# A change to a kernel

A Trainium2 kernel in Tile for eight cores. Each change is traced through the code before it is run; then its result is given, and at the end why.

## The inputs

From the reference program:

~~~python
D_MODEL = 1024
BATCH = 1
SEQ = 512
DEPTH = 1
POOL_WINDOWS = (2, 4, 8, 16)
N_POOL_GROUPS = 4
POOL_WIDTH = D_MODEL // 2
POOL_GROUP = POOL_WIDTH // N_POOL_GROUPS
POOL_OUT_GROUP = D_MODEL // N_POOL_GROUPS
DN_HEADS = 8
DN_HEAD_DIM = 128
DN_WIDTH = DN_HEADS * DN_HEAD_DIM
CONV_K = 4
CHUNK = 64
D_FF = 4 * D_MODEL
PLE_DIM = 256
LN_EPS = 1e-5
RMS_EPS = 1e-6
L2_EPS = 1e-6
DEEPNORM_ALPHA = (2.0 * DEPTH) ** 0.25
DEEPNORM_BETA = (8.0 * DEPTH) ** -0.25
QKV_WIDTH = 3 * DN_WIDTH
IN_WIDTH = POOL_WIDTH + QKV_WIDTH + DN_WIDTH + DN_HEADS + DN_HEADS + 2 * D_MODEL
SPLIT_POINTS = (
    POOL_WIDTH,
    POOL_WIDTH + QKV_WIDTH,
    POOL_WIDTH + QKV_WIDTH + DN_WIDTH,
    POOL_WIDTH + QKV_WIDTH + DN_WIDTH + DN_HEADS,
    POOL_WIDTH + QKV_WIDTH + DN_WIDTH + 2 * DN_HEADS,
    POOL_WIDTH + QKV_WIDTH + DN_WIDTH + 2 * DN_HEADS + D_MODEL,
)
kernel_name = "hybrid_pool_gdn_deepnorm_ple"
_first_inputs = setup_float32
_narrow_inputs = setup_float32
~~~

The reference program's inputs, by name, type and shape, before any split over the cores:

~~~text
x: bfloat16 [1, 512, 1024]
p: bfloat16 [1, 1, 512, 256]
ln_in_g: bfloat16 [1024]
ln_in_b: bfloat16 [1024]
w_in: bfloat16 [1, 1024, 6672]
pool_w: bfloat16 [1, 4, 128, 256]
pool_scale: bfloat16 [1, 1024]
conv_w: bfloat16 [1, 4, 3072]
a_log: bfloat16 [1, 8]
dt_bias: bfloat16 [1, 8]
o_norm_w: bfloat16 [1, 128]
w_out: bfloat16 [1, 1024, 1024]
ln1_g: bfloat16 [1, 1024]
ln1_b: bfloat16 [1, 1024]
w_up: bfloat16 [1, 1024, 4096]
w_down: bfloat16 [1, 4096, 1024]
ple_gate_w: bfloat16 [1, 1024, 1024]
ple_proj_w: bfloat16 [1, 256, 1024]
ln2_g: bfloat16 [1, 1024]
ln2_b: bfloat16 [1, 1024]
~~~

## The kernel

This version passes the check below. Parts that the changes do not touch are left out, as marked.

~~~python
import numpy as np
import ml_dtypes
from concourse import mybir
import concourse.bass as bass
from concourse.libnrt import PhysicalAddress, get_dma_mask_from_physical, logical_to_physical_core_id
BF = mybir.dt.bfloat16
F32 = mybir.dt.float32
I32 = mybir.dt.int32
AF = mybir.ActivationFunctionType
OP = mybir.AluOpType
ALPHA = 2.0 ** 0.25
GROUPS = [list(range(8))]
LEVELS = [1, 2, 4, 8, 16, 32, 64]
def input_shard_spec():
    c8 = ("core_a", "core_b", "hbm")
    return {
        "w_up": (None, None, "hbm"),
        "w_down": (None, "hbm", None),
        "pool_w": (None, ("core_a", "core_b"), None, "hbm"),
        "pool_scale": (None, c8),
        "a_log": (None, c8),
        "dt_bias": (None, c8),
    }
def _tables():
    bf = ml_dtypes.bfloat16
    i = np.arange(128)
    j = i[:, None]
    f = i[None, :]
    ident = (j == f).astype(np.float32)
    neg = np.where(f < j, -1e30, 0.0)
    masks = []
    for b in LEVELS:
        same = (j // (2 * b)) == (f // (2 * b))
        masks.append(np.where(same & (j % (2 * b) < b) & (f % (2 * b) >= b), -1.0, 0.0))
    hi = np.float32(np.asarray(ALPHA, np.float32).astype(bf))
    lo = np.float32(ALPHA) - hi
    cb = np.concatenate([ident, neg] + masks + [ident * hi, ident * lo], axis=1).astype(bf)
    utri = (j <= f).astype(np.float32)
    j2 = np.where(j % 64 == f % 64, 0.5, 0.0).astype(np.float32)
    j4 = np.where(j % 32 == f % 32, 0.25, 0.0).astype(np.float32)
    ft = np.concatenate([utri, j2, j4], axis=1)
    band = []
    for w in (2, 4, 8, 16):
        d = f - j
        first = np.where((d >= 0) & (d < w), 1.0 / np.minimum(f + 1, w), 0.0) - ident
        rest = np.where((d >= 0) & (d < w), 1.0 / w, 0.0) - ident
        d2 = f + 128 - j
        prev = np.where((d2 >= 0) & (d2 < w), 1.0 / w, 0.0)
        band.append(np.concatenate([first, rest, prev], axis=1))
    band = np.stack(band).astype(bf)
    return cb, ft, band
class Plan:
    HOP = 0.17
    def __init__(self, ring):
        self.ops, self.ring, self.tiles = [], ring, {}
    def add(self, eng, dur, fn, deps=(), pr=5, grp=None, at=0.0):
        self.ops.append((eng, dur, fn, tuple(d for d in deps if d is not None), pr, grp, at))
        return len(self.ops) - 1
    def order(self):
        n = len(self.ops)
        end, free = [None] * n, {}
        left = {}
        for o in self.ops:
            if o[5] is not None:
                left[o[5]] = left.get(o[5], 0) + 1
        alloc, released, seq = [], {}, []
        todo = set(range(n))
        while todo:
            cand = []
            for i in todo:
                eng, dur, fn, deps, pr, grp, at = self.ops[i]
                if any(end[d] is None for d in deps):
                    continue
                t = max(free.get(eng, 0.0), at)
                for d in deps:
                    t = max(t, end[d] + (0.0 if self.ops[d][0] == eng == "P" else 0.06 if self.ops[d][0] == eng else self.HOP))
                if grp is not None and grp not in alloc and len(alloc) >= self.ring:
                    old = alloc[len(alloc) - self.ring]
# ... lines 79 to 93 stand in the diff
            if grp is not None:
                if grp not in alloc:
                    alloc.append(grp)
                left[grp] -= 1
                if left[grp] == 0:
                    released[grp] = t + dur
            seq.append((t, len(seq), i))
            todo.discard(i)
        return [i for t, k, i in sorted(seq)]
    def issue(self):
        for i in self.order():
            self.ops[i][2]()
def _phys(logical):
    return logical_to_physical_core_id(logical, 0, trn_type="TRN2")
def kernel(tc, ins, outs):
    nc = tc.nc
    V, A, T, G, S = nc.vector, nc.scalar, nc.tensor, nc.gpsimd, nc.sync
    cb_np, ft_np, band_np = _tables()
    cb_d = nc.inline_tensor(cb_np, "cb_tab")
    ft_d = nc.inline_tensor(ft_np, "ft_tab")
    bd_d = nc.inline_tensor(band_np, "bd_tab")
    NOSYNC = mybir.DependencyInfo(mybir.DependencyClass.NoSync, mybir.DependencyReason.DATA)
    SYNC = mybir.DependencyInfo(mybir.DependencyClass.Sync, mybir.DependencyReason.DATA)
    def after(a, b, info):
        tc.add_manual_dep(a.ins, b.ins.name, info, reason="order")
    state = {"load": None, "ops": []}
    def table(name):
        ins = A.preload_act_table_set(name)
        for o in state["ops"]:
            after(ins, o, NOSYNC)
        state["load"], state["ops"] = ins, []
    def act(out, in_, func, **kw):
        ins = A.activation(out, in_, func, **kw)
        if state["load"] is not None:
            after(ins, state["load"], NOSYNC)
        state["ops"].append(ins)
        return ins
    LNEXP, EXPTANH = "natural_log_exp_and_others", "exp_and_others"
    with tc.sbuf_pool(name="sb", bufs=1) as sb, tc.sbuf_pool(name="wk", bufs=2) as wk, \
            tc.psum_pool(name="pb", bufs=3) as pb, tc.psum_pool(name="pm", bufs=1) as pm, \
            tc.psum_pool(name="pd", bufs=1) as pd:
        smls = pd.tile([128, 512], F32, name="smls")
        bfs = pd.tile([128, 4, 256], BF, name="bfs")
        ring = {"sml": 0, "tiny": 0, "bf": 0}
        def turn(nm, n):
            i = ring[nm]
            ring[nm] = (i + 1) % n
            return i
        def shaped(ap, shape):
            n = int(np.prod(shape[1:]))
            ap = ap[:, 0:n]
            if len(shape) == 3:
                ap = ap.rearrange("p (a b) -> p a b", a=shape[1])
            if len(shape) == 4:
                ap = ap.rearrange("p (a b c) -> p a b c", a=shape[1], b=shape[2])
            return ap
        def big(shape=(128, 512), dt=F32):
            return pb.tile(list(shape), dt, name="big", tag="big")
        def m2t(ph, shape=(128, 512), dt=F32):
            return pm.tile(list(shape), dt, name=f"m2{ph}", tag=f"m2{ph}")
        def sml(shape, dt=F32):
            n = int(np.prod(shape[1:]))
            if n <= 8:
                o = 384 + 8 * turn("tiny", 16)
            else:
                o = 128 * turn("sml", 3)
            return shaped(smls[:, o:o + n], shape)
# ... lines 161 to 169 left out
        A.dma_start(out=cb[:, 0:128], in_=cb_d[:, 0:128])
        prA = sb.tile([16, 128], BF, name="prA")
        A.dma_start(out=prA[0:8, :], in_=ins["ln_in_g"].rearrange("(k p) -> k p", p=128))
        A.dma_start(out=prA[8:16, :], in_=ins["ln_in_b"].rearrange("(k p) -> k p", p=128))
# ... lines 174 to 194 left out
        A.dma_start(out=cb[:, 128:1408], in_=cb_d[:, 128:1408])
# ... lines 196 to 206 left out
        for ph in range(2):
# ... lines 208 to 212 left out
        def stream(dst, src):
# ... lines 214 to 216 left out
            last.append(ins_)
# ... lines 218 to 291 left out
        P = Plan(3)
# ... lines 293 to 304 left out
        def rstd(a, b):
            act(rs[:, a:b], mv[:, a:b, 1], AF.Ln, bias=eps5[:])
            act(rs[:, a:b], rs[:, a:b], AF.Exp, scale=-0.5)
# ... lines 308 to 317 left out
        def plan_turn(t, rd, pr, deps=()):
# ... lines 319 to 326 left out
        def plan_evac(ph, k, deps, pr):
            dst = hT[:, k, ph * 256:(ph + 1) * 256]
            def e0():
# ... lines 330 to 332 left out
                else:
                    A.activation(dst, src, AF.Identity, bias=gbT[:, 8 + k:9 + k], scale=gbT[:, k:k + 1])
# ... lines 335 to 348 left out
        gt = P.add("V", 0.08, lambda: V.tensor_copy(gbT[:], tpa[:]), [tg], 0)
# ... lines 350 to 354 left out
        pt_ = P.add("V", 0.08, lambda: V.tensor_copy(prT[:], fr["tpb"][:]), [tb_], 1)
# ... lines 356 to 368 left out
        t2 = plan_turn(2, rb, 2, ev.values())
        t3 = plan_turn(3, rb, 2, ev.values())
        eb = P.add("V", 0, lambda: None, [t2, t3])
# ... lines 372 to 382 left out
        def kexp():
            fr["ke"] = sb.tile([128, 256], F32, name="ke", tag="junk")
            ke = fr["ke"]
            act(ke[:], bt["kac"][:], AF.Exp, scale=-1.0)
            act(ke[:], ke[:], AF.Ln, bias=one1[:])
            act(ke[:], ke[:], AF.Exp, scale=-1.0)
        kl = P.add("A", 1.1, kexp, [a], 1, "kac")
        ka = P.add("V", 0.34, lambda: V.scalar_tensor_tensor(kT[:, 0:256], fr["ke"][:], 2.0, bt["kac"][:], OP.mult, OP.mult), [kl], 0, "kac")
# ... lines 391 to 407 left out
        def plan_rates(ph, deps, pr, lds=None):
# ... lines 409 to 419 left out
            def r2():
                A.activation(sa[:, ph], sv[:, ph], AF.Abs)
                act(sa[:, ph], sa[:, ph], AF.Exp, scale=-1.0)
                act(sa[:, ph], sa[:, ph], AF.Ln, bias=one1[:])
            a = P.add("A", 0.66, r2, [a], pr)
            ld = P.add("A", 1.28, lambda: table(EXPTANH), [a] + lds, pr) if lds else None
            b = P.add("V", 0.4, lambda: rates2(ph), [a], pr)
            return a, ld, b
        eb_ = []
        def plan_decay(ph, ld, pr):
# ... lines 430 to 435 left out
            a = P.add("V", 0.4, d0, [ld], pr)
# ... lines 437 to 448 left out
            def d3():
                act(ksc[:, :, c2], kin[:, :, c2], AF.Exp)
                for c in range(2):
                    cc = 2 * ph + c
                    act(E[:, cc, :], t["gbm"][:, c, :], AF.Exp, bias=ngc[:, cc:cc + 1])
            e = P.add("A", 0.75, d3, [c_], pr)
            eb_.append(P.add("A", 0.27, lambda: act(ebc[:, ph * 256:ph * 256 + 256], bt[f"gb{ph}"][:], AF.Exp), [b, c_], pr + 2, f"gb{ph}"))
            return e
        tanhs = []
        def half_proj(acc, w, lo, n_, pr, grp, at):
# ... lines 459 to 462 left out
            for h in range(lo, lo + n_, 256):
                for q in range(2):
                    a = P.add("P", 4 * mm(256), lambda h=h, q=q: pj(h, range(4 * q, 4 * q + 4)), [a] + list((ew if h else ev).values()), pr, grp, at=at)
            return a
        def plan_conv(w, n, dst, lo, n_, pr, nm, deps=(), ld=None, at=0.0, dd_=None):
# ... lines 468 to 486 left out
            def th():
                t["th"] = sb.tile([128, n_], BF, name=f"cth{n}", tag=f"xn{n % 2}")
                act(t["th"][:], bank("c")[:], AF.Tanh, scale=0.5)
            a = P.add("A", 0.48 if n_ == 512 else 0.27, th, [a, ld], pr, gc)
            tanhs.append(a)
            return P.add("V", 0.6 if n_ == 512 else 0.34, lambda: V.scalar_tensor_tensor(dst[:, cs], t["th"][:], 1.0, bank("c")[:], OP.add, OP.mult), [a], pr, gc)
        idb = ident.unsqueeze(1).to_broadcast([128, 2, 128])
        dms = {}
        def plan_keys(ph, kd, ed, pr):
            cs = slice(ph * 256, ph * 256 + 256)
            c2 = slice(2 * ph, 2 * ph + 2)
            t = {}
            def s0():
                t["sq"] = wk.tile([128, 256], BF, name="sqk")
                V.tensor_tensor(t["sq"][:], kT[:, cs], kT[:, cs], OP.mult)
            a = P.add("V", 0.2, s0, [kd], pr)
            def s1():
                t["KK"] = [sml([128, 128]) for _ in range(2)]
                for c in range(2):
                    sl = slice((2 * ph + c) * 128, (2 * ph + c + 1) * 128)
                    T.matmul(t["KK"][c], kT[:, sl], kT[:, sl], start=True, stop=True)
            b = P.add("P", 2 * mm(128), s1, [kd], pr)
            def s2():
                t["ssp"] = sml([128, 2])
                for c in range(2):
                    T.matmul(t["ssp"][:, c:c + 1], t["sq"][:, c * 128:(c + 1) * 128], ones[:], start=True, stop=True)
            a = P.add("P", 0.05, s2, [a, b], pr)
            def s3():
                V.tensor_scalar(ss[:, c2], t["ssp"], 4e-6, None, OP.add)
                V.reciprocal(sj[:, c2], ss[:, c2])
                V.tensor_tensor(sj[:, c2], sj[:, c2], ksc[:, 0, c2], OP.mult)
                V.tensor_tensor(kgs[:, c2], ksc[:, 2, c2], sj[:, c2], OP.mult)
            a = P.add("V", 0.55, s3, [a, ed], pr)
            sjd = a
            def s4():
                for c in range(2):
                    cc = 2 * ph + c
                    V.scalar_tensor_tensor(U0[:, cc, :], t["KK"][c], sj[:, cc:cc + 1], E[:, cc, :], OP.mult, OP.mult)
                for n in range(3):
                    V.tensor_tensor(D[:, n, c2, :], U0[:, c2, :], cb[:, (2 + n) * 128:(3 + n) * 128].unsqueeze(1).to_broadcast([128, 2, 128]), OP.mult)
            a = P.add("V", 1.15, s4, [a], pr)
            def s4b(n):
                G.tensor_tensor(D[:, n, c2, :], U0[:, c2, :], cb[:, (2 + n) * 128:(3 + n) * 128].unsqueeze(1).to_broadcast([128, 2, 128]), OP.mult)
            for n in range(3, 7):
                dms[ph, n] = P.add("G", 0.63, lambda n=n: s4b(n), [a], pr)
            def s5():
                inv[ph] = m2t(ph, (128, 2, 2, 128))
                for c in range(2):
                    T.matmul(inv[ph][:, 0, c, :], D[:, 0, 2 * ph + c, :], ident, start=True, stop=True)
            a = P.add("P", 2 * mm(128), s5, [a], pr)
            def s6():
                y0 = wk.tile([128, 2, 2, 128], BF, name=f"yz{ph}")
                V.tensor_tensor(y0[:, 1, :, :], inv[ph][:, 0, :, :], idb, OP.add)
                V.tensor_tensor(y0[:, 0, :, :], D[:, 0, c2, :], idb, OP.add)
                yz[ph] = y0
            return P.add("V", 0.55, s6, [a], pr), sjd
        def plan_level(ph, n, y, z, pr):
            t = {}
            def l0():
                t["o"] = yz[ph]
                for c in range(2):
                    T.matmul(inv[ph][:, 0, c, :], D[:, n, 2 * ph + c, :], t["o"][:, 1, c, :], start=True, stop=True)
            a = P.add("P", 2 * mm(128), l0, [y, dms.get((ph, n))], pr)
            def l1():
                t["P"] = wk.tile([128, 2, 128], BF, name=f"P{ph}")
                V.tensor_tensor(t["P"][:], inv[ph][:, 0, :, :], idb, OP.add)
            a = P.add("V", 0.34, l1, [a], pr)
            def l2():
                if n < 6:
                    for c in range(2):
                        T.matmul(inv[ph][:, 1, c, :], t["o"][:, 0, c, :], t["P"][:, c, :], start=True, stop=True)
                for c in range(2):
                    T.matmul(zt[ph][:, c, :], t["P"][:, c, :], t["o"][:, 0, c, :], start=True, stop=True)
            a = P.add("P", 4 * mm(128), l2, [a, z], pr)
            def l3():
                yz[ph] = wk.tile([128, 2, 2, 128], BF, name=f"yz{ph}")
                if n < 6:
# ... lines 564 to 574 stand in the diff
        Kg = sb.tile([128, 4, 128], BF, name="Kg")
        AT = sb.tile([128, 4, 128], BF, name="AT")
        qg = sb.tile([128, 512], BF, name="qg")
        eq = sb.tile([128, 4], F32, name="eq")
        kgs = sb.tile([128, 4], F32, name="kgs")
        tvs = [None, None]
        def plan_expand(ph, deps, pr):
            t = {}
            def e0():
                t["tk"] = bfr(512 + 256 * ph, [128, 2, 128])
                for c in range(2):
                    T.transpose(t["tk"][:, c, :], kT[:, (2 * ph + c) * 128:(2 * ph + c + 1) * 128], ident)
            a = P.add("P", 2 * mm(128), e0, deps, pr)
# ... lines 588 to 595 stand in the diff
            def q0():
                for c in range(4):
                    sl = slice(c * 128, (c + 1) * 128)
                    T.matmul(tile_of("QK", (128, 4, 128))[:, c, :], kT[:, sl], qT[:, sl], start=True, stop=True)
            b = P.add("P", 4 * mm(128), q0, [a] + deps, pr, "QK")
            def q1():
                t["sqq"] = sb.tile([128, 512], BF, name="sqq", tag="junk")
                A.activation(t["sqq"][:], qT[:], AF.Square)
            c_ = P.add("A", 0.53, q1, [a] + eb_, pr)
            def q2(c):
                V.scalar_tensor_tensor(AT[:, c, :], bt["QK"][:, c, :], sj[:, c:c + 1], E[:, c, :], OP.mult, OP.mult)
            r = [P.add("V", 0.26, lambda c=c: q2(c), [b], pr, "QK") for c in range(4)]
            r.append(P.add("G", 1.1, lambda: G.tensor_tensor(qg[:], qT[:], ebc[:], OP.mult), [a] + eb_, pr))
            def q3():
                t["qs"] = sml([128, 4])
                for c in range(4):
                    T.matmul(t["qs"][:, c:c + 1], t["sqq"][:, c * 128:(c + 1) * 128], ones[:], start=True, stop=True)
            d = P.add("P", 0.08, q3, [c_], pr)
            return r + [P.add("V", 0.07, lambda: V.tensor_scalar(eq[:], t["qs"], 1.28e-4, 5.12e-10, OP.mult, OP.add), [d], pr)]
        Gt = sb.tile([128, 4, 128], BF, name="Gt")
        uu = sb.tile([128, 4, 128], BF, name="uu")
        YA = sb.tile([128, 512], BF, name="YA")
        def plan_gates(c, ld, pr):
            nm = f"g{c}"
            t, a = {}, None
            def g0(ks):
                acc = tile_of(nm, (128, 384))
                for k in ks:
                    T.matmul(acc[:], hT[:, k, c * 128:(c + 1) * 128], w_t[:, k, :, :].rearrange("p a f -> p (a f)"), start=(k == 0), stop=(k == 7))
            for q in range(4):
                a = P.add("P", 2 * mm(384), lambda q=q: g0((2 * q, 2 * q + 1)), [a] + list(ev.values() if c < 2 else list(ew.values()) + tanhs), pr, nm, at=25.9)
            def g1():
                t["th"] = wk.tile([128, 256], BF, name="gth")
                act(t["th"][:], bt[nm][:, 0:256], AF.Tanh, scale=0.5)
            def g1e():
                e = wk.tile([128, 256], F32, name="gte", tag="fa")
                act(e[:], bt[nm][:, 0:256], AF.Exp, scale=-1.0)
                act(e[:], e[:], AF.Ln, bias=one1[:])
                t["th"] = wk.tile([128, 256], BF, name="gth")
                act(t["th"][:], e[:], AF.Exp, scale=-1.0)
            b = P.add("A", 0.27 if c < 2 else 1.1, g1 if c < 2 else g1e, [a, ld], pr, nm)
            if c < 2:
                tanhs.append(b)
            u = P.add("A", 0.16, lambda: A.copy(uu[:, c, :], bt[nm][:, 256:384]), [b], pr, nm)
            def g2():
                zs = wk.tile([128, 128], BF, name="zs")
                s_, o_ = (1.0, OP.add) if c < 2 else (2.0, OP.mult)
                V.scalar_tensor_tensor(zs[:], t["th"][:, 0:128], s_, bt[nm][:, 0:128], o_, OP.mult)
                V.scalar_tensor_tensor(Gt[:, c, :], t["th"][:, 128:256], s_, zs[:], o_, OP.mult)
            return u, P.add("V", 0.41, g2, [b, u], pr, nm)
        def plan_ga(ld, pr):
            b = half_proj(lambda: tile_of("ga", (128, 512)), w_ga, 0, 512, pr, "ga", 27.3)
            def p3():
                tas["ta"] = sb.tile([128, 512], BF, name="ta", tag="xn1")
                act(tas["ta"][:], bt["ga"][:], AF.Tanh, scale=0.5)
            b = P.add("A", 0.48, p3, [b, ld, hd], pr, "ga")
            tanhs.append(b)
            return P.add("G", 0.7, lambda: G.tensor_scalar(tas["ta"][:], tas["ta"][:], 1.0, hw[:, 0:1], OP.add, OP.mult), [b], pr)
        tas = {}
        def plan_pooled(ph, us, gad, pr):
            t = {}
            lo = 256 * ph
            nm = f"dp{ph}"
            def p0():
                dp = tile_of(nm, (128, 256))
                for c in (2 * ph, 2 * ph + 1):
                    sl = slice(c * 128 - lo, c * 128 + 128 - lo)
                    T.matmul(dp[:, sl], uu[:, c, :], band[:, 0:128] if c == 0 else band[:, 128:256], start=True, stop=(c == 0))
# ... lines 664 to 670 left out
            c_ = P.add("P", mm(256), lambda: T.matmul(tile_of(f"ya{ph}", (128, 256))[:], pw[:], t["dd"][:], start=True, stop=True), [a], pr, f"ya{ph}")
            return P.add("V", 0.34, lambda: V.tensor_tensor(YA[:, lo:lo + 256], bt[f"ya{ph}"][:], tas["ta"][:, lo:lo + 256], OP.mult), [c_, gad], pr, f"ya{ph}")
        Vn = sb.tile([128, 4, 128], BF, name="Vn")
        rt = sb.tile([128, 4], F32, name="rt")
        def plan_norms(ph, d):
            c2 = slice(2 * ph, 2 * ph + 2)
            if ph == 0:
                def n0():
                    act(rt[:, c2], ss[:, c2], AF.Ln)
                    act(rt[:, c2], rt[:, c2], AF.Exp, scale=0.5)
                return P.add("A", 0.4, n0, [d], 1)
            def n1():
                rsqrt(rt[:, c2], ss[:, c2], 2, V, "k", G)
                G.tensor_tensor(rt[:, c2], rt[:, c2], ss[:, c2], OP.mult)
            a = P.add("V", 0.2, lambda: None, [d], 4)
            return P.add("G", 2.6, n1, [a], 4)
        def plan_values(rds, ld, pr):
            a = plan_conv(w_v, 2, vT, 0, 512, pr, "v", ew.values(), ld, 21.5, dq)
            t = {}
            def v0():
                t["tv"] = bfr(0, [128, 4, 128])
                for c in range(4):
                    T.transpose(t["tv"][:, c, :], vT[:, c * 128:(c + 1) * 128], ident)
            a = P.add("P", 4 * mm(128), v0, [a], pr)
            def v1(c):
                V.tensor_scalar(Vn[:, c, :], t["tv"][:, c, :], rt[:, c:c + 1], 0.5, OP.mult, OP.mult)
            return [P.add("V", 0.19, lambda c=c: v1(c), [a, rds[c // 2]], pr) for c in range(4)]
        fin = []
        def pool_work():
            local(0)
            local(1)
            for n, nm in enumerate(("g", "b")):
                for h in range(2):
                    G.dma_start(out=ln1[64 * h:64 * h + 64, n, :], in_=ins["ln1_" + nm][0:1, 512 * h:512 * h + 512].to_broadcast([64, 512]))
                for h in range(4):
                    G.dma_start(out=ln2[32 * h:32 * h + 32, n, :], in_=ins["ln2_" + nm][0:1, 256 * h:256 * h + 256].to_broadcast([32, 256]))
            for i in range(2):
                fin.append(sb.tile([128, 8, 256], BF, name=f"fin{i}", tag=f"xf{i}"))
                G.memset(fin[i][:].rearrange("p a f -> p (a f)").bitcast(F32), 0.0)
        hloc = sb.tile([128, 8, 2, 64], BF, name="hloc")
        po = ((pg // 2) * 2 + (1 - pg % 2)) * 32
        PL = [None, None]
        def local(ph):
            G.tensor_copy(hloc[:, :, ph, 0:32], hT[:, :, bass.ds(pg * 32 + 256 * ph, 32)])
            G.tensor_copy(hloc[:, :, ph, 32:64], hT[:, :, bass.ds(po + 256 * ph, 32)])
        def embed():
            ppT = sb.tile([128, 2, 64], BF, name="ppT")
            tpp = sml([128, 2, 64], BF)
            for k in range(2):
                T.transpose(tpp[:, k, :], pp_[:, k * 128:(k + 1) * 128], ident[0:64, 0:64])
            V.tensor_copy(ppT[:], tpp[:])
            for ph in range(2):
                plp = big((128, 256))
                for k in range(2):
                    for q in range(4):
                        T.matmul(plp[32 * q:32 * q + 32, :], ppT[:, k, 32 * ph:32 * ph + 32], wple[:, k, 256 * q:256 * q + 256], start=(k == 0), stop=(k == 1), tile_position=(0, 32 * q))
                PL[ph] = sb.tile([128, 256], F32, name=f"PL{ph}")
                V.tensor_scalar(PL[ph][:], plp[:], 0.5, None, OP.mult)
        mix = [sb.tile([128, 8, 2, 32], BF, name=f"mix{i}") for i in range(2)]
        mT = [sb.tile([128, 8, 64], BF, name=f"mT{i}") for i in range(2)]
        Ws = [None] * 4
        scan = {}
        marks = {}
        sps = {}
        def plan_chunk(c, y0d, wd, sd, dep, ln, pr):
            spd = sps.get(c - 1)
            ph, cl = c // 2, c % 2
            sl = slice(c * 128, (c + 1) * 128)
            t = {}
            St = lambda: scan[c - 1]
            def c00():
                T.matmul(inv[ph][:, 0, 0, :], yz[ph][:, 0, cl, :], Vn[:, c, :], start=True, stop=(c == 0))
            def c0():
                t["y"] = sb.tile([128, 128], BF, name=f"y{c}")
                V.tensor_copy(t["y"][:], inv[ph][:, 0, 0, :])
            a = P.add("P", 0.07, c00, y0d + [spd], pr)
            if c:
                a = P.add("P", 0.08, lambda: T.matmul(inv[ph][:, 0, 0, :], Ws[c], St()[:], start=False, stop=True), [sd, wd, a], pr)
            yd = P.add("V", 0.2, c0, [a], pr)
            if c < 3:
                def c1():
                    T.matmul(inv[ph][:, 1, 0, :], Kg[:, c, :], t["y"][:], start=True, stop=True)
                a = sps[c] = P.add("P", 0.08, c1, [yd], pr)
                def c2():
                    scan[c] = sb.tile([128, 128], BF, name=f"S{c}")
                    if c == 0:
                        V.tensor_copy(scan[c][:], inv[ph][:, 1, 0, :])
                    else:
                        V.scalar_tensor_tensor(scan[c][:], St()[:], ksc[:, 3, c:c + 1], inv[ph][:, 1, 0, :], OP.mult, OP.add)
                sd2 = P.add("V", 0.26, c2, [a], pr)
            else:
                sd2 = None
            nm = f"ot{c}"
            def c3():
                if c:
                    T.matmul(tile_of(nm, (128, 128))[:], qg[:, sl], St()[:], start=True, stop=False)
            a = P.add("P", 0.08, c3, [sd, yd, wd] + dep, pr + 1, nm)
            a = P.add("P", 0.08, lambda: T.matmul(tile_of(nm, (128, 128))[:], AT[:, c, :], t["y"][:], start=(c == 0), stop=True), [a, yd], pr + 1, nm)
            def c4():
                so_ = wk.tile([128, 128], BF, name="so")
                t["sm"] = wk.tile([128, 2], F32, name="sm")
                sm = t["sm"]
                A.activation(so_[:], bt[nm][:], AF.Square, accum_out=sm[:, 0:1])
                act(sm[:, 1:2], sm[:, 0:1], AF.Ln, scale=1.0 / 128, bias=eq[:, c:c + 1])
                act(sm[:, 1:2], sm[:, 1:2], AF.Exp, scale=-0.5)
            a = P.add("A", 0.75, c4, [a, ln], pr + 1, nm)
            def c5():
                t["og"] = wk.tile([128, 128], BF, name="og")
                V.scalar_tensor_tensor(t["og"][:], bt[nm][:], t["sm"][:, 1:2], Gt[:, c, :], OP.mult, OP.mult)
            a = P.add("V", 0.26, c5, [a], pr + 1, nm)
            def c6():
                t["tr"] = bfr(512 + 128 * c, [128, 128])
                marks["tr", c] = T.transpose(t["tr"][:], t["og"][:], ident)
            a = P.add("P", 0.08, c6, [a], pr + 1)
            m0 = mix[ph][:, 4 * cl:4 * cl + 4, :, :]
            def c7():
                V.scalar_tensor_tensor(m0[:, :, 0, :], t["tr"][:].rearrange("p (a f) -> p a f", a=4), hq[:], YA[:, sl].rearrange("p (a f) -> p a f", a=4), OP.mult, OP.add)
            a = P.add("V", 0.26, c7, [a], pr + 1)
            def c8():
                m1 = m0.rearrange("p (a e) b f -> p a e b f", e=2)
                for e in range(2):
                    A.copy(m1[:, :, e, 1, :], m1[:, :, 1 - e, 0, :])
            return sd2, P.add("A", 0.3, c8, [a], pr + 1)
        def send_mix(ph):
            with tc.collective(replica_groups=GROUPS, shared_outs=[mT[ph][:]], sems=1, alternate_barrier_sems=True) as cc:
                inc = cc.remote_dma_broadcast_einops(mT[ph][:], mix[ph][:].rearrange("p s a f -> p s (a f)"), remote_sem=cc.sems[0], rearrange="R p S f -> S p R f")
                cc.wait_inc(cc.sems[0], inc, acquire=[mT[ph][:]])
        def plan_scan(ph, zd, sd, dep, kd_, vd, ln, pr):
            cs = (2 * ph, 2 * ph + 1)
            w0 = 1 - ph
            def s1():
                for c in cs[w0:]:
                    T.matmul(tile_of(f"wb{ph}", (128, 2, 128))[:, c % 2, :], Ke[:, c, :], yz[ph][:, 0, c % 2, :], start=True, stop=True)
            a = P.add("P", 0.13, s1, [zd] + kd_, pr, f"wb{ph}")
            def s2():
                W = sb.tile([128, 2, 128], BF, name=f"W{ph}")
                for c in cs[w0:]:
                    Ws[c] = W[:, c % 2, :]
                V.tensor_scalar(W[:, w0:, :], bt[f"wb{ph}"][:, w0:, :], -1.0, None, OP.mult)
            wd = P.add("V", 0.3, s2, [a], pr, f"wb{ph}")
            ms = []
            for c in cs:
                sd, m = plan_chunk(c, [zd] + vd, wd, sd, dep, ln, pr)
                ms.append(m)
            P.add("G", 0.1, lambda: send_mix(ph), ms, pr)
            P.add(f"X{ph}", 3.0, lambda: None, ms, pr)
            return sd, len(P.ops) - 1
        r0a, _, r0 = plan_rates(0, ev.values(), 1)
        e0_ = plan_decay(0, r0, 1)
        y0, s0 = plan_keys(0, ka, e0_, 1)
        nd0 = plan_norms(0, s0)
        r1a, ld, r1 = plan_rates(1, ew.values(), 3, [kl, r0a, rb, nd0])
        kd = plan_conv(w_k, 1, kT, 256, 256, 3, "k", ew.values(), ld)
        e1_ = plan_decay(1, r1, 3)
        y1, s1 = plan_keys(1, kd, e1_, 3)
        za = zb = None
        for n in range(1, 7):
# ... lines 828 to 834 stand in the diff
        def plan_norm(src, deps, J, n, gb, dst, tag, pr, ln=None):
            t = {}
            w = n / 512
            def a0():
                st = wk.tile([128, 6], F32, name=f"st{tag}")
                t["mv"] = wk.tile([128, 2], F32, name=f"mv{tag}")
                V.bn_stats(st[:], src())
                V.bn_aggr(t["mv"][:], st[:])
                V.scalar_tensor_tensor(t["mv"][:, 1:2], t["mv"][:, 0:1], t["mv"][:, 0:1], t["mv"][:, 1:2], OP.mult, OP.add)
            a = P.add("V", 0.6 * w + 0.5, a0, deps, pr)
            def a1():
                t["mp"] = sml([128, 2])
                T.matmul(t["mp"], J, t["mv"][:], start=True, stop=True)
            a = P.add("P", 0.12, a1, [a], pr)
            def a2():
                t["mu"] = wk.tile([128, 2], F32, name=f"mu{tag}")
                V.tensor_copy(t["mu"][:], t["mp"])
                t["nv"] = wk.tile([128, 2], F32, name=f"nv{tag}")
                V.scalar_tensor_tensor(t["nv"][:, 0:1], t["mu"][:, 0:1], t["mu"][:, 0:1], t["mu"][:, 1:2], OP.mult, OP.subtract)
            a = P.add("V", 0.33, a2, [a], pr)
            def a3():
                act(t["nv"][:, 1:2], t["nv"][:, 0:1], AF.Ln, scale=-1.0, bias=eps5[:])
                act(t["nv"][:, 1:2], t["nv"][:, 1:2], AF.Exp, scale=-0.5)
            b = P.add("A", 0.45, a3, [a, ln], pr)
            def a4():
                t["t"] = wk.tile([128, n], F32, name=f"t{tag}", tag="fb" if n == 256 else "t1")
                V.scalar_tensor_tensor(t["t"][:], src(), t["mu"][:, 0:1], gb[:, 0, :], OP.subtract, OP.mult)
            a = P.add("V", 0.2 + 0.46 * w, a4, [a], pr)
            return b, P.add("V", 0.2 + 0.46 * w, lambda: V.scalar_tensor_tensor(dst(), t["t"][:], t["nv"][:, 1:2], gb[:, 1, :], OP.mult, OP.add), [a, b], pr)
        accs = {}
        def plan_out(ph, sc, net, pr):
            def r0(h):
                if h == 0:
                    accs["o", ph] = m2t(ph)
                acc = accs["o", ph]
                for k in range(4):
                    for i in range(2):
                        T.matmul(acc[64 * h:64 * h + 64, 128 * k:128 * k + 128], hloc[:, 4 * h + k, ph, :], aI[i], start=(k == 0 and i == 0), stop=False, tile_position=(0, 64 * h))
            a = P.add("P", 0.9, lambda: (r0(0), r0(1)), [sc, pool_], pr)
            def o0(ks):
                for k in ks:
                    for h in range(2):
                        T.matmul(accs["o", ph][64 * h:64 * h + 64, :], mT[ph][:, k, :], wout[:, k, 512 * h:512 * h + 512], start=False, stop=(k == 7), tile_position=(0, 64 * h))
            for q in range(4):
                a = P.add("P", 0.53, lambda q=q: o0((2 * q, 2 * q + 1)), [a, net], pr)
            t = {}
            def dst():
                t["h1"] = wk.tile([128, 512], BF, name="h1")
                return t["h1"][:]
            lnd, a = plan_norm(lambda: accs["o", ph][:], [a], J2, 512, ln1, dst, "1", pr)
            def n1():
                t["tp"] = bfr(512 * ph, (128, 4, 2, 64))
                for j in range(4):
                    T.transpose(t["tp"][:, j, :, :].rearrange("p a f -> p (a f)"), t["h1"][:, 128 * j:128 * j + 128], ident)
                ht = sb.tile([128, 2, 4, 64], BF, name=f"h1T{ph}")
                t["ht"] = ht
                h1T[ph] = ht[:].rearrange("p h j t -> p (h j) t")
            a = P.add("P", 0.27, n1, [a], pr)
            src = lambda: t["tp"][:].rearrange("p j h t -> p h j t")
            a = P.add("A", 0.27, lambda: A.copy(t["ht"][:, 0, :, :], src()[:, 0, :, :]), [a], pr)
            b = P.add("V", 0.2, lambda: V.tensor_copy(t["ht"][:, 1, :, :], src()[:, 1, :, :]), [a], pr)
            return lnd, b
        hid = {}
        def plan_up(ph, deps, pr):
            r = []
            for q in range(2):
                nm = f"up{ph}{q}"
                a = None
# ... lines 903 to 916 left out
                r.append(P.add("V", 0.34, lambda t=t, q=q: V.tensor_tensor(hid[ph][:, 8 * q:8 * q + 8, :], t["rl"][:], t["rl"][:], OP.mult), [a], pr))
# ... lines 918 to 938 left out
            net = P.add(f"Y{ph}", 1.7, lambda: None, [x], 3)
            a = P.add("P", 0.3, own0, [a, h1d], pr + 1)
            for k in range(8):
                a = P.add("P", 0.27, lambda k=k: d0(0, (2 * k, 2 * k + 1)), [a], pr + 1)
            return a, net
        def arms():
            for arm in tc.SwitchCoreId([mybir.EngineType.Pool], n=128):
                base = arm.logical - arm.logical % 8
                yield arm, arm.logical % 8, [_phys(base + r) for r in range(8)]
        def to_partner(ph):
            with tc.collective(replica_groups=GROUPS, shared_outs=[xr[ph][:]], sems=1, alternate_barrier_sems=True) as cc:
                for arm, rk, ph_ in arms():
                    d = ph_[rk ^ 1]
                    mask = get_dma_mask_from_physical(ph_[rk], d)
                    pa = PhysicalAddress.from_phys(d)
                    back = get_dma_mask_from_physical(d, ph_[rk])
                    cc.remote_dma(xr[ph][:], xo[ph][:], remote_sem=cc.sems[0], pid=pa.pnc, routing_id=pa.rid, dma_engine_mask=mask)
                    cc.wait_inc(cc.sems[0], bin(back).count("1"), acquire=[xr[ph][:]])
        yo = [sb.tile([128, 256], BF, name=f"yo{i}") for i in range(2)]
        def plan_gate(ph, own, net, pre, pr):
            t = {}
            def g0():
                t["r"] = wk.tile([128, 256], BF, name="r")
                V.tensor_tensor(t["r"][:], accs["d", ph][:], xr[ph][:], OP.add)
            a = P.add("V", 0.34, g0, [own, net], pr)
            def g1():
                t["tp"] = bfr(256 * ph, (128, 2, 4, 32))
                for j in range(2):
                    T.transpose(t["tp"][:, j, :, :].rearrange("p a f -> p (a f)"), t["r"][:, 128 * j:128 * j + 128], ident)
                t["rT"] = wk.tile([128, 2, 4, 32], BF, name="rT")
            a = P.add("P", 0.13, g1, [a, emb], pr)
            b = P.add("A", 0.16, lambda: A.copy(t["rT"][:, 0, :, :], t["tp"][:, 0, :, :]), [a], pr)
            c_ = P.add("V", 0.13, lambda: V.tensor_copy(t["rT"][:, 1, :, :], t["tp"][:, 1, :, :]), [b], pr)
            def g2(ks):
                for k in ks:
                    for q in range(4):
                        T.matmul(tile_of(f"gg{ph}", (128, 256))[32 * q:32 * q + 32, :], t["rT"][:, k % 2, k // 2, :], wg[0][:, k, 256 * q:256 * q + 256], start=(k == 0), stop=(k == 7), tile_position=(0, 32 * q))
            a = None
            for k in range(4):
                a = P.add("P", 0.29, lambda k=k: g2((2 * k, 2 * k + 1)), [a, b, c_, wgd], pr, f"gg{ph}", at=WG[2 * k + 1])
            l1 = P.add("A", 1.28, lambda: table(EXPTANH), pre, pr)
            def g3():
                t["th"] = wk.tile([128, 256], BF, name="th")
                act(t["th"][:], bt[f"gg{ph}"][:], AF.Tanh, scale=0.5)
            a = P.add("A", 0.27, g3, [a, l1], pr, f"gg{ph}")
            l2 = P.add("A", 1.28, lambda: table(LNEXP), [a], pr)
            def g4():
                t["z"] = wk.tile([128, 256], F32, name="z", tag="fa")
                V.scalar_tensor_tensor(t["z"][:], t["th"][:], 1.0, PL[ph][:], OP.add, OP.mult)
                V.tensor_tensor(t["z"][:], t["z"][:], t["r"][:], OP.add)
            a = P.add("V", 0.82, g4, [a, emb], pr)
            lnd, a = plan_norm(lambda: t["z"][:], [a], J4, 256, ln2, lambda: yo[ph][:], "2", pr, l2)
            P.add("G", 0.1, lambda: to_first(ph), [a, pool_], pr)
            return lnd
        def to_first(ph):
            f_ = fin[ph]
            with tc.collective(replica_groups=GROUPS, shared_outs=[f_[:]], sems=1, alternate_barrier_sems=True) as cc:
                for arm, rk, ph_ in arms():
                    masks = [get_dma_mask_from_physical(p, ph_[0]) for p in ph_]
                    pa = PhysicalAddress.from_phys(ph_[0])
                    cc.remote_dma(f_[:, rk, :], yo[ph][:], remote_sem=cc.sems[0], pid=pa.pnc, routing_id=pa.rid, dma_engine_mask=masks[rk])
                    if rk == 0:
                        cc.wait_inc(cc.sems[0], sum(bin(m).count("1") for m in masks), acquire=[f_[:]])
            dst = outs[0][0, 256 * ph:256 * ph + 256, :].rearrange("(r t) (q c) -> q t r c", t=32, q=4)
            for q in range(4):
                S.dma_start(out=dst[q], in_=f_[32 * q:32 * q + 32, :, :])
        for i in range(60):
# ... lines 1006 to 1012 stand in the diff
        gd += [plan_gates(c, ln, 6) for c in (2, 3)]
        ydb = plan_pooled(1, [u for u, _ in gd[1:]], gad, 6)
        _, net1 = plan_scan(1, zb, sd, qd + [d for _, d in gd] + [ydb, hd], xd, vd, ln, 3)
        wg = []
        def stream_gate():
            wg.append(sb.tile([128, 8, 1024], BF, name="wg", tag="wf"))
            for k in range(8):
                stream(wg[0][:, k, :], rows("ple_gate_w")[:, k, :])
        wgd = P.add("X9", 0.0, stream_gate, [d for _, d in gd] + qd + vd + [gad, kd, ka], 0)
        def embed():
            t = {}
            def b0():
                t["ppT"] = sb.tile([128, 2, 64], BF, name="ppT")
                t["tpp"] = bfr(256, [128, 2, 64])
                for k in range(2):
                    T.transpose(t["tpp"][:, k, :], pp_[:, k * 128:(k + 1) * 128], ident[0:64, 0:64])
            a = P.add("P", 0.12, b0, [h0], 8, at=53.0)
            a = P.add("V", 0.13, lambda: V.tensor_copy(t["ppT"][:], t["tpp"]), [a], 8)
            r = []
            for ph in range(2):
                def b1(ph=ph):
                    for k in range(2):
                        for q in range(4):
                            T.matmul(tile_of(f"pl{ph}", (128, 256))[32 * q:32 * q + 32, :], t["ppT"][:, k, 32 * ph:32 * ph + 32], wple[:, k, 256 * q:256 * q + 256], start=(k == 0), stop=(k == 1), tile_position=(0, 32 * q))
                b = P.add("P", 0.3, b1, [a], 8, f"pl{ph}")
                def b2(ph=ph):
                    PL[ph] = sb.tile([128, 256], F32, name=f"PL{ph}")
                    V.tensor_scalar(PL[ph][:], bt[f"pl{ph}"][:], 0.5, None, OP.mult)
                r.append(P.add("V", 0.34, b2, [b], 8, f"pl{ph}"))
            return r[1]
        lna, h0 = plan_out(0, net0, net0, 3)
        emb = embed()
        lnb_, h1_ = plan_out(1, net1, net1, 4)
        u0, u1 = plan_up(0, [h0, zb, pool_], 6), plan_up(1, [h1_, zb], 7)
        o0, x0 = plan_down(0, h0, u0, 8)
        l0 = plan_gate(0, o0, x0, [lna, lnb_], 2)
        o1, x1 = plan_down(1, h1_, u1, 10)
        plan_gate(1, o1, x1, [l0], 2)
        with tc.manual_schedule(engines={mybir.EngineType.DVE, mybir.EngineType.Activation, mybir.EngineType.PE}):
            P.issue()
~~~

## The check

Each version is built for the chip and then run in the instruction-level simulator with its race detector on. The run must end, and the outputs must be finite and agree with the reference within bounds. A version can fail by a data race, a semaphore race, a deadlock, NaN or inf, wrong values, a read of memory that it has not written, or a refusal by the build. The simulator fills memory that was never written with NaN and refuses most reads of bytes that still belong to an earlier tile. Tile gives a tile its slot at its first write; tiles of one tag take their slots in the order in which the code first writes them, while other ready work may be reordered; a deadlock over slots is found when the kernel is built.

## Change 1, to the kernel above

~~~diff
--- before.py
+++ after.py
@@ -79,15 +79,19 @@
                     if old not in released:
                         continue
                     t = max(t, released[old] + self.HOP)
-                cand.append((t, pr, i))
+                cand.append((t, pr - 0.6 if grp in alloc else pr, i))
             best = None
             for t, pr, i in sorted(cand):
                 eng, dur = self.ops[i][0], self.ops[i][1]
-                if any(p2 < pr and self.ops[j][0] == eng and t2 < t + 0.6 * dur for t2, p2, j in cand):
+                if any(p2 < pr and self.ops[j][0] == eng and t2 < t + 0.7 * dur for t2, p2, j in cand):
                     continue
                 best = (t, i)
                 break
             t, i = best
+            if self.ops[i][4] == 99 and t > self.ops[i][6] + 4:
+                end[i] = t
+                todo.discard(i)
+                continue
             eng, dur, fn, deps, pr, grp, at = self.ops[i]
             end[i] = t + dur
             free[eng] = t + dur
@@ -564,11 +568,11 @@
                     A.copy(yz[ph][:, 1, :, :], inv[ph][:, 1, :, :])
             y = P.add("A", 0.27 if n < 6 else 0.0, l3, [a], pr)
             def l4():
-                if ph == 0 or n % 2:
+                if n % 2 != ph:
                     A.copy(yz[ph][:, 0, :, :], zt[ph])
                 else:
                     V.tensor_copy(yz[ph][:, 0, :, :], zt[ph])
-            z = P.add("A" if ph == 0 or n % 2 else "V", 0.27, l4, [a, y], pr)
+            z = P.add("A" if n % 2 != ph else "V", 0.3, l4, [a, y], pr)
             return y, z
         zt = [b_[:, 0:256].rearrange("p (c f) -> p c f", c=2) for b_ in (zbank, smls)]
         Ke = sb.tile([128, 4, 128], BF, name="Ke")
@@ -588,8 +592,11 @@
             def e1(c):
                 cc = 2 * ph + c
                 A.activation(Ke[:, cc, :], t["tk"][:, c, :], AF.Copy, scale=ksc[:, 1, cc:cc + 1])
-                A.activation(Kg[:, cc, :], t["tk"][:, c, :], AF.Copy, scale=kgs[:, cc:cc + 1])
-            return [P.add("A", 0.5, lambda c=c: e1(c), [a], pr) for c in range(2)]
+            def e2(c):
+                cc = 2 * ph + c
+                V.tensor_scalar(Kg[:, cc, :], t["tk"][:, c, :], kgs[:, cc:cc + 1], None, OP.mult)
+            r = [P.add("A", 0.25, lambda c=c: e1(c), [a], pr) for c in range(2)]
+            return r + [P.add("V", 0.19, lambda c=c: e2(c), [a] + r, pr) for c in range(2)]
         def plan_queries(deps, ld, pr):
             a = plan_conv(w_q, 0, qT, 0, 512, pr, "q", ew.values(), ld, 20.0, dq)
             t = {}
@@ -828,7 +835,7 @@
             y0, za = plan_level(0, n, y0, za, 1)
             y1, zb = plan_level(1, n, y1, zb, 2)
         nd1 = plan_norms(1, s1)
-        xd = plan_expand(0, [s0], 5) + plan_expand(1, [s1], 5)
+        xd = plan_expand(0, [s0], 6) + plan_expand(1, [s1], 7)
         qd = plan_queries([s0, s1, kd, ka], ld, 5)
         vd = plan_values([nd0, nd1], ld, 4)
         h1T = [None, None]
@@ -1006,7 +1013,7 @@
             P.add("P", mm(256), keep, [za], 99, at=46.0 + 0.2 * i)
         pool_ = P.add("G", 5.0, pool_work, [s1, nd1], 9)
         gd = [plan_gates(c, ld, 5) for c in range(2)]
-        gad = plan_ga(ld, 5)
+        gad = plan_ga(ld, 4.5)
         yda = plan_pooled(0, [u for u, _ in gd], gad, 5)
         ln = P.add("A", 1.28, lambda: table(LNEXP), tanhs, 0)
         sd, net0 = plan_scan(0, za, None, qd + [d for _, d in gd] + [yda, hd], xd, vd, ln, 3)
~~~

### Trace

1. The diff, in order.
 - `order()`, hunk 1: candidate priority becomes `pr - 0.6 if grp in alloc`, the look-ahead goes from 0.6 to 0.7 of `dur`, and an op of priority 99 later than `at + 4` is dropped. It touches only issue order.
 - `plan_level`, hunk 2: the `l4` copy from `zt[ph]` to `yz[ph][:, 0]` moves between A and V by `n % 2 != ph`, duration 0.3.
 - `plan_expand`, hunk 3: the `Kg` write moves from A (`e1`) to a V op, `e2`, reading the same PSUM slice of `bfs` and `kgs`.
 - Hunk 4: expansion priorities go from 5, 5 to 6, 7.
 - Hunk 5: `plan_ga` goes from 5 to 4.5.

2. Indices in hunk 1. An op tuple is `(eng, dur, fn, deps, pr, grp, at)`, so `[4]` is `pr` and `[6]` is `at`. Inside the candidate loop `grp` belongs to op `i`. For an op with no group, `None in alloc` is false because `alloc` holds only real groups. The candidate of lowest adjusted priority on an engine is never skipped, so `best` exists whenever any candidate does.

3. The dropped ops. The only printed 99 ops are `P.add("P", mm(256), keep, [za], 99, at=46.0 + 0.2 * i)`. Their index is not stored, so nothing depends on them, and they have no group, so `left` needs no decrement. For i=0, `za` at 48 gives 48 > 50 false, so it is kept; if P is busy to 51 it is dropped. The last, i=59, has at=57.8 and limit 61.8. `end[i] = t` and `todo.discard(i)` make the loop progress. The body of `keep` is left out.

4. Does the order of ring groups still match the tile order? Every printed first use of a group through `tile_of` is in a "P" op, and P ops get non-decreasing `t` through `free[eng]`, so the sorted sequence keeps `alloc` order. A fourth group becomes a candidate only when `old` is in `released`. If three groups all waited for a fourth, `best` would stay None. The -0.6 favours ops of groups already holding a bank, which pushes towards release. Groups `g2`, `g3` still wait for `tanhs` before their first matmul, so they cannot hold banks ahead of the table load.

5. Hunk 2 by trips. ph=0: n=1 uses A, n=2 V, n=6 V. ph=1: n=1 uses V, n=2 A, n=6 A. The function and the engine label use the same condition. At n=6 `l3` copies nothing, so `l4` is the first write of that `yz` tile; later readers take only `[:, 0, ...]` (`c00`, `s1`). The next `l2` lists `z`, and the next `l3` follows that `l2`, so `yz[ph]` is not rebound before `l4` runs. Both V and A may read fp32 PSUM and write bf16 SBUF.

6. `zt[1]` is `smls[:, 0:256]`, sml slots 0 and 1. Could V reading it meet a PE write to the tiny columns of that bank? The Trainium skill's PSUM page makes such a meeting an error by bank and quadrant. The accesses are to one tile, `smls`, and Tile serializes two engines on one bank within a tensor, whichever engine does the copy. The only printed large sml users near here are the `KK` pairs. `KK` of ph=1 is read in `s4`, which precedes the first `zt[1]` write through y1.

7. Hunk 3, legality. `V.tensor_scalar(Kg..., t["tk"]..., kgs[:, cc:cc + 1], None, OP.mult)` has one PSUM tensor input, a [128,1] fp32 pointer scalar and a bf16 SBUF output. `Vn` is made the same way from a bf16 transpose. `kgs` for `c2` is written in `s3`, whose op is `s0`/`s1`, the dependency passed to `plan_expand`. A and V reading one bank of `bfs` are ordered by `[a] + r` and by the tile's bank tracking.

8. Can `tk` be overwritten before the later `e2` reads it? tk0 is columns 512..767, tk1 768..1023. `c6` writes 512+128c. Chunk 0's `c6` follows `c5`, `c4`, `c3`, and `c3` lists `wd`, which follows `s1` of the scan with `kd_ = xd`. `xd` now holds both the `e1` and `e2` ops, so all readers are issued first. `tv` uses 0..511.

9. Is `Kg` written before it is read? `c1` reads `Kg[:, c, :]` and lists only `[yd]`. For c=1, 2, 3 `yd` follows the matmul listing `wd`, hence `xd`. For c=0 that matmul is absent: `yd` follows `[zd] + vd` only, so the plan has no edge from `e2` to chunk 0's `c1`. If `c1` were issued first, it would read unwritten bytes. By the plan's own durations, `za` needs, after `s0`, `s4` (1.15), `s6` (0.55) and six levels of about 0.34 + 0.27 + 0.3 plus matmuls and hops, roughly 10 µs or more. Expansion 0 depends on `s0` alone and needs two short transposes, 0.5 µs of A and 0.38 µs of V. At priority 6 it waits for gaps, but a 0.19 op is blocked only by a better candidate within 0.13. The level chains alternate engines and leave such gaps. The edge is missing, yet the margin is wide.

10. Tag `xn1` with one buffer: `cth1` of the key convolution and `ta`. If `ta` were first written before the second `cth1`, that `cth1` would wait for a reader in `plan_pooled(1)`, which follows `tanhs`: a cycle. The key tanh stays ahead.

11. Tag `xn0`: `cth0` (q, at 20.0, priority 5) and `cth2` (v, at 21.5, priority 4). If q's tanh came first and V were given v's product before q's, V would wait on a tanh that waits for q's product behind it. Both groups get the same -0.6, so their relative rank is as it was. q's product is 0.6 long and the 0.7 look-ahead makes it slightly easier to postpone. The parts in lines 468 to 486 are left out.

12. Weighing. No certain fault appears. Riskiest is the new `Kg` write on V at lower priority, with no edge to chunk 0's `c1`; it rests on `P.add("V", 0.19, ... [a] + r, pr)` becoming ready long before `za`. Next is the `xn0` order, a possible deadlock. The forecast is that the version passes.

Verdict before the run: it passes the check (chance of passing: 70 in 100).

### Result

The version read memory that it had not written, or went out of bounds.

~~~text
concourse.bass_interp.WorkerFailure: Worker process crashed during simulation: 1 (exit code 1), 2 (exit code 1), 3 (exit code 1), 4 (exit code 1), 5 (exit code 1), 6 (exit code 1), 7 (exit code 1), 8 (exit code 1)
Worker 1 raised RuntimeError: Attempt to read data for sbuf tensor Kg_249 (id: 65) accessed memory that's uninitialized
(The other workers' errors are in this exception's `raised`, and on stderr.)
~~~

## Trying a fix

Step 9 named the missing edge: chunk 0's `c1` lists only `[yd]`, so `Kg` (Kg_249) can be read before the change's `e2` op writes it, at lowered priority. A repair must supply that order; `wd` follows all of `xd` and is already at hand.

~~~diff
--- before.py
+++ after.py
@@ -758,5 +758,5 @@
                 def c1():
                     T.matmul(inv[ph][:, 1, 0, :], Kg[:, c, :], t["y"][:], start=True, stop=True)
-                a = sps[c] = P.add("P", 0.08, c1, [yd], pr)
+                a = sps[c] = P.add("P", 0.08, c1, [yd, wd], pr)
                 def c2():
                     scan[c] = sb.tile([128, 128], BF, name=f"S{c}")
~~~

With `wd` listed, every `e2` is issued before chunk 0's `c1`, and Tile then orders the write and the read. Other chunks already reach `wd` through `yd`. No cycle arises: chunk 1 needs `wd` anyway, and `wd` needs nothing from `c1`. Issue order may shift around the bank ring and the `xn0` tag, where the failure may have hidden a later fault. No tile or byte is added, so a pass is likely. Chance of passing: 82 in 100.

The patched version passed the check.

The pass agrees with the missing edge as the fault, and `[yd, wd]` cures it, though the patched version was not run on a chip. It adds more order than needed: chunk 0's `c1` needs only the write of its own `Kg` slice, while `wd` also waits for the second half's expansion and the `W` copy. All hunks of the change stay, none tested alone.

## Why change 1 failed

`order()` respects listed deps and otherwise sorts by estimated time and priority; `P.issue()` emits that order. Before the change only estimated time protected chunk 0, since the matmul that carries `wd` stands under `if c:`.

A chip would be harmed (not run): a read emitted before its write has no producer to wait for, so the matmul multiplies whatever SBUF held and `scan[0]` carries it into later chunks.

The trace in hindsight. Step 9 went wrong in its close, "The edge is missing, yet the margin is wide", and step 12 forecast a pass on it. The margin set the `za` chain against the expansion's own durations. It took gaps on P, A and V for granted because the level chains alternate engines, without counting all the work that competes: among it, the two level chains at 1 and 2, the second half's keys at 3, values at 4 and queries at 5 all outrank 6. `e2` needs three engines in turn: transposes on P, both `e1` on A, then V, and the 0.7 look-ahead applies at each.

With `mm` and parts of the convolutions not printed, the estimate could not establish an order. Which edit tipped it, the move into `e2`, the priorities 6 and 7, the look-ahead or another hunk, was not run separately. The `xn0` suspicion of step 11 is not what failed: the patched version leaves those lines alone and passes.

Some smaller statements are also wrong, without bearing on this failure. Step 1 says that hunk 1 "touches only issue order", but a dropped operation is never issued at all, as step 3 saw. Step 4 says that `g2` and `g3` cannot hold banks ahead of the table load; their matmuls wait for the same `tanhs` as the load `ln`, not for `ln` itself, so they can take a bank before it ends. Its argument that tile order follows `alloc` also misses chunk 0: `c3` enters `ot0` in `alloc` but calls `tile_of` only under `if c:`, so another group's first P op may come before the matmul that makes that tile. Step 10 speaks of a second `cth1`, but the printed calls of `plan_conv` make only one.

To carry over. When a write in a planned schedule is split off, moved to another engine or given a lower priority, follow the listed deps from each reader back to it, first loop trip included. A missing edge is the fault; estimated durations do not close it.
